# A change to a kernel

A Trainium2 kernel in raw Bass. Each change is traced through the code before it is run; then its result is given, and at the end why.

## The inputs

From the reference program:

~~~python
D_MODEL = 1024
BATCH = 1
SEQ = 512
DEPTH = 2
MIX_WIDTH = D_MODEL
ATTN_HEAD_DIM = 128
ATTN_HEADS = (MIX_WIDTH // 2) // ATTN_HEAD_DIM
ATTN_WIDTH = ATTN_HEADS * ATTN_HEAD_DIM
IDX_HEADS = 8
IDX_HEAD_DIM = 64
TOPK_MAX = 256
LRU_WIDTH = MIX_WIDTH - ATTN_WIDTH
LRU_BLOCKS = 8
LRU_BLOCK = LRU_WIDTH // LRU_BLOCKS
CONV_WIDTH = 4
LRU_C = 8.0
D_FF = 4 * D_MODEL
ROPE_THETA = 10000.0
Q_BLOCK = 128
LN_EPS = 1e-5
N_MOD = 6
SPLIT_SIZES = (ATTN_WIDTH, ATTN_WIDTH, ATTN_WIDTH,
               IDX_HEADS * IDX_HEAD_DIM, IDX_HEAD_DIM, IDX_HEADS,
               LRU_WIDTH, LRU_WIDTH)
IN_COLS = sum(SPLIT_SIZES)
kernel_name = "hymba_dsa_rglru_deepnorm_adaln"
~~~

The reference program's inputs, by name, type and shape:

~~~text
x: float32 [1, 512, 1024]
c: float32 [1, 1024]
positions: int32 [1, 512]
w_mod: float32 [2, 1024, 6144]
b_mod: float32 [2, 6144]
w_in: float32 [2, 1024, 3144]
conv_w: float32 [2, 4, 512]
conv_b: float32 [2, 512]
w_gate_a: float32 [2, 8, 64, 64]
b_gate_a: float32 [2, 512]
w_gate_x: float32 [2, 8, 64, 64]
b_gate_x: float32 [2, 512]
lru_lambda: float32 [2, 512]
g_attn_out: float32 [2, 512]
g_lru_out: float32 [2, 512]
w_out: float32 [2, 1024, 1024]
ln1_g: float32 [2, 1024]
ln1_b: float32 [2, 1024]
w_up: float32 [2, 1024, 4096]
w_down: float32 [2, 4096, 1024]
ln2_g: float32 [2, 1024]
ln2_b: float32 [2, 1024]
~~~

## The kernel

This version passes the check below. Parts that the changes do not touch are left out, as marked.

~~~python
import numpy as np
import concourse.bass as bass
from concourse import mybir
from contextlib import ExitStack
F32 = mybir.dt.float32
F32R = mybir.dt.float32r
I32 = mybir.dt.int32
ALU = mybir.AluOpType
ACT = mybir.ActivationFunctionType
AX_X = mybir.AxisListType.X
P = 128
DEPTH, D, T, DFF = 2, 1024, 512, 4096
DK = D // P
TT = T // P
HEADS, DH = 4, 128
IDX_HEADS, IDX_DH = 8, 64
# ... lines 17 to 19 left out
LT = LW // P
CONV = 4
LRU_C = 8.0
# ... lines 23 to 46 left out
VEC = {}
# ... lines 48 to 51 left out
    VEC[_name] = (_at, _n)
    _at += _n
NV = _at
# ... lines 55 to 57 left out
FIRST_STAGES = DK // 2
MOD_ROWS = LATE_PAIRS // 2
QUAD = 32
QUADS = P // QUAD
# ... lines 62 to 99 left out
def trunk_kernel(nc, A, out):
    ctx = ExitStack()
    with ctx:
        top = [(nc.sbuf_base + 63) // 64 * 64]
        def place(nbytes):
            at = top[0]
# ... lines 106 to 108 left out
        def sb(name, shape, dt=F32, at=None):
            n = 4 * int(np.prod(shape[1:]))
            return nc.alloc_sbuf_tensor_at(name, shape, dt, offset=place(n) if at is None else at)
        K2 = 4 * T
# ... lines 113 to 125 left out
        b_last = sb("b_last", [P, D], F32, a_at + 10 * K2)
        b_at = place(16 * K2)
        b_hi = sb("b_hi", [P, DK, T], F32R, b_at)
        b_lo = sb("b_lo", [P, DK, T], F32R, b_at + 8 * K2)
# ... lines 130 to 132 left out
        q = sb("q_rot", [P, HEADS, T], F32, b_at + 4 * K2)
        k = sb("k_rot", [P, HEADS, T], F32, b_at + 8 * K2)
        v = sb("v_tok", [P, TT, AW], F32, b_at + 12 * K2)
# ... lines 136 to 138 left out
        w_lo_at = place(8 * K2)
        w_lo = sb("w_lo", [P, PAIRS, 2, T], F32R, w_lo_at)
        kiwi_raw = sb("kiwi_raw", [P, DK, KIWI], F32, b_at + 12 * K2)
        kiwi_hi = sb("kiwi_hi", [P, DK, KIWI], F32R, b_at + 12 * K2 + 4 * DK * KIWI)
        kiwi_lo = sb("kiwi_lo", [P, DK, KIWI], F32R, b_at + 12 * K2 + 8 * DK * KIWI)
# ... lines 144 to 153 left out
        xc_at = place(4 * K2)
        xc = sb("xc", [P, LT, T], F32, xc_at)
        first_mod = [sb(f"first_mod{n}", [P, DK, 2 * P], F32, at) for n, at in enumerate(
            [mod_at, mod_at + 4 * K2, b_at + 8 * K2, b_at + 12 * K2, xr_at, xc_at, mod_at, mod_at + 4 * K2])]
        yg_at = place(4 * K2)
# ... lines 159 to 166 left out
        c_rows = sb("c_rows", [DK, P], F32, acc_at + 2 * K2)
        ln_s = sb("ln_s", [P, T], F32, acc_at)
        ln_q = sb("ln_q", [P, T], F32, acc_at + K2)
        causal = sb("causal", [P, TT * P])
        full_at = place(2 * K2)
        rel = sb("idx_rel", [P, 2, T], F32, full_at)
        probs_t = sb("probs_t", [P, 2, T], F32, full_at)
        full = sb("unsplit", [P, 2, T], F32, full_at)
        diag = sb("diag", [P, TT, P], F32, full_at)
        diag_l = sb("diag_lru", [P, TT, P], F32, yg_at)
        mod_rows = sb("mod_rows", [P, T], F32, yg_at + K2)
        at_full = sb("attn_full", [P, 2, T], F32, yg_at + 2 * K2)
        rope_at = place(4 * K2)
        ring = sb("turned_ring", [P, RING, T], F32, rope_at)
        relu = sb("ff_relu", [P, 2, T], F32, rope_at)
        ffsq = sb("ff_square", [P, 2, T], F32, rope_at + 2 * K2)
        attn_lo = sb("attn_lo", [P, HEADS, T], F32R, rope_at)
# ... lines 184 to 190 stand in the diff
        ident = sb("ident", [P, P])
        ones_d = sb("ones_d", [P, P])
        csil = sb("csil", [P, DK])
        csil_w = sb("csil_window", [P, DK, 2 * MOD_ROWS - 1])
# ... lines 195 to 206 left out
        spt = sb("spt", [P, 4, DEPTH, LT])
        negm, rsum, rinv = (small[:, n, :] for n in range(3))
        attn_ss, mix_var, mix_root = small[:, 3, 0:TT], small[:, 3, TT:TT + 2 * TT], stat[:, 4:6, :].rearrange("p a t -> p (a t)")
        banks = [ctx.enter_context(nc.psum_tensor(f"bank{b}", [P, T], F32)) for b in range(8)]
        def sem(name):
            return ctx.enter_context(nc.semaphore(name))
# ... lines 213 to 222 left out
        mod_used = sem("mod_used")
# ... lines 224 to 239 left out
        sq_ready = sem("squares_ready")
        ln_sq_s, ln_q_s, ln_s_s = sem("ln_squared"), sem("ln_q_added"), sem("ln_s_added")
        var_done, root_done = sem("var_done"), sem("root_done")
        diag_done = sem("diag_done")
# ... lines 244 to 250 stand in the diff
        p_pe, p_act, p_dve = sem("p_pe"), sem("p_act"), sem("p_dve")
        p_ang, p_sin = sem("p_angles"), sem("p_sines")
        y_turned = [sem(f"y_turned{b}") for b in range(8)]
        gb_in, y_centred, y_rooted, y_scaled, stored = (sem(n) for n in ("gb_in", "y_centred", "y_rooted", "y_scaled", "stored"))
# ... lines 255 to 261 left out
            def settle(self):
                if self.n:
                    self.eng.wait_ge(self.s, self.n)
# ... lines 265 to 269 left out
        def layers(eng, body):
            for l in range(DEPTH):
# ... lines 272 to 276 left out
        def vcol(name, j=0, n=1, src=vec):
            at, _ = VEC[name]
            return vec[:, at + j:at + j + n]
# ... lines 280 to 289 left out
        def pair_views(name, p):
# ... lines 291 to 293 left out
            for s in range(2):
                for head in range(2):
                    src = raw[:, p, s, :].rearrange("p (m head half d) -> p head m half d", m=4, head=2, half=2)[:, head]
                    hi, lo = (w[:, p, s, :].rearrange("p (m half head d) -> p head m half d", m=4, head=2, half=2)[:, head]
                              for w in (w_hi, w_lo))
                    pieces.append((src, hi, lo))
            return pieces
        block = ctx.enter_context(nc.Block())
        def load_first_mod(eng, s, half):
            col = half * D + s * 2 * P
            eng.dma_start(first_mod[2 * s + half][:, :, :], A["w_mod"][0, :, col:col + 2 * P]
                          .rearrange("(k p) n -> p k n", p=P)).then_inc(first_mod_in[2 * s + half], 16)
        @block.sync
        def _(sp):
            def load_pair(src, l, name, p, c=None):
                g = group_at(name, l, c)
                sp.wait_ge(lo_split, g * PAIRS + (p + 1))
                sp.sem_inc(loads_begun, 1)
                sp.dma_start(raw[:, p, :, :], src).then_inc(raw_in[p], 16)
            def load_in(l, name, p):
                load_pair(A["w_in"][l, 2 * p * P:(2 * p + 2) * P, COL[name]:COL[name] + T]
                          .rearrange("(k p) n -> p k n", p=P), l, name, p)
            for s in range(FIRST_STAGES):
# ... lines 317 to 322 stand in the diff
                    for p in range(PAIRS):
                        if l or name != "qi":
                            load_in(l, name, p)
                    if name == "qi":
                        sp.wait_ge(full_s[7], uses_before(7, "out13", l))
                        sp.wait_ge(mod_used, 4)
                        sp.sem_inc(loads_begun, 1)
                        sp.dma_start(kiwi_raw[:, :, :], A["w_in"][l, :, COL["kiwi"]:COL["kiwi"] + KIWI]
# ... lines 331 to 345 left out
                chunks(sp, l, chunk)
            layers(sp, layer)
            sp.wait_ge(full_s[7], uses_before(7, "up13", DEPTH - 1, NC - 1) + 1)
            for dst, name in ((g_last, "ln2_g"), (b_last, "ln2_b")):
                sp.dma_start(dst[:, :], A[name][DEPTH - 1:DEPTH, :].broadcast_to([P, D])).then_inc(gb_in, 16)
            def store(n, half):
                sp.dma_start(out[0, n * P:(n + 1) * P, half * T:(half + 1) * T],
                             ys[:, n, half * T:(half + 1) * T]).then_inc(stored, 16)
            for n in range(TT):
                sp.wait_ge(y_left, n + 1)
                store(n, 0)
                sp.wait_ge(y_right, n + 1)
                store(RIGHT_ORDER[n], 1)
            sp.wait_ge(stored, 16 * 2 * TT)
        @block.gpsimd
        def _(pool):
            gp = nc.gpsimd
            gp.memset(ident[:, :], 0.0).then_inc(p_const, 1)
            pool.wait_ge(p_const, 1)
            gp.affine_select(out=ident[:, :], in_=ident[:, :], compare_op=ALU.not_equal, fill=1.0, base=0,
                             pattern=[[-1, P]], channel_multiplier=1).then_inc(p_const, 1)
# ... lines 367 to 376 stand in the diff
            last_block = causal[:, (TT - 1) * P:]
            gp.affine_select(out=last_block, in_=last_block, compare_op=ALU.is_ge, fill=-BIG, base=0,
                             pattern=[[-1, P]], channel_multiplier=1).then_inc(p_const, 1)
            gp.memset(ones_d[:, :], 1.0 / D).then_inc(p_const, 1)
            gp.memset(blk[:, :, :, :], 0.0).then_inc(p_const, 1)
# ... lines 382 to 388 stand in the diff
                for g, name in enumerate(("w_gate_a", "w_gate_x")):
                    for par in range(2):
                        pool.dma_start(blk[64 * par:64 * par + 64, g, :, 64 * par:64 * par + 64],
                                       A[name][l, :, :, :].rearrange("(t two) c d -> two c t d", two=2)[par])\
# ... lines 393 to 402 left out
                for n in range(LATE_PAIRS):
                    pool.wait_ge(mod_used, l * MOD_PAIRS + (NEXT_PAIRS + n + 1 - MR))
# ... lines 405 to 412 left out
                def next_loads(c):
                    for n in range(2):
                        pool.wait_ge(mod_used, l * MOD_PAIRS + c * 2 + (NEXT_PAIRS + LATE_PAIRS + n + 1 - MR))
                        pool.dma_start(mod_raw[:, n, :, :], A["w_mod"][l + 1, :, bass.ds(c * T + 2 * n * P, 2 * P)]
                                       .rearrange("(k p) n -> p k n", p=P)).then_inc(mod_in[n], 16)
                def sums(at):
                    for m in range(1, DK - 1):
                        pool.wait_ge(ln_sq_s, at * DK + (m + 1))
                        if m > 1:
                            pool.wait_ge(ln_q_s, at * (DK - 2) + (1 + m))
                        gp.tensor_tensor(ln_q[:, :], ln_q[:, :], ln_sq[:, m % 2, :], ALU.add).then_inc(ln_q_s, 1)
                if l < DEPTH - 1:
                    next_loads(0)
                sums(l * 2)
                if l < DEPTH - 1:
# ... lines 428 to 436 left out
        def _(pe):
            mm = nc.tensor.matmul
            def turn(dst, src, idn):
                return nc.tensor.transpose(dst, src, idn)
# ... lines 441 to 450 stand in the diff
                    pe.wait_ge(first_rows_s, s)
                for half in range(2):
                    pe.wait_ge(first_mod_in[2 * s + half], 16)
                    for kk in range(DK):
                        at = kk % QUADS * QUAD
                        last = mm(banks[7][at:at + MOD_ROWS, half * 2 * P:(half + 1) * 2 * P],
                                  csil_w[:, kk, MOD_ROWS - 1:2 * MOD_ROWS - 1], first_mod[2 * s + half][:, kk, :],
                                  start=(half == 0 and kk < QUADS), stop=(half == 1 and kk >= DK - QUADS))
                    last.then_inc(mod_used, 1)
                pe.wait_ge(x_in[s], 16)
                for m in (2 * s, 2 * s + 1):
                    if s:
                        pe.wait_ge(x_scaled, m - 1)
                    for n in range(TT):
                        last = turn(banks[5 + m % 2][:, n * P:(n + 1) * P], xs[:, n, m * P:(m + 1) * P], ident[:, :])
                    last.then_inc(x_turned, 1)
            def first_cols(s):
                pe.wait_ge(first_rows_s, s + 1)
                for t in range(TT):
                    at = DK + s * TT + t
                    last = mm(banks[4][:, at:at + 1], first_rows[:, s % 2, t * P:(t + 1) * P], quad_rows[:, 0:1],
                              start=True, stop=True)
                last.then_inc(first_cols_s, 1)
            def summed_pair(col, tiles, count):
# ... lines 475 to 478 left out
                last.then_inc(mod_used, 1)
            def late_mod(l, n):
# ... lines 481 to 485 left out
                for kk in range(DK):
                    at = kk % QUADS * QUAD
                    o = banks[7][at:at + MOD_ROWS, n % 2 * 2 * P:(n % 2 + 1) * 2 * P]
                    last = mm(o, csil_w[:, kk, MOD_ROWS - 1 - row:2 * MOD_ROWS - 1 - row], mod_raw[:, n % MR, kk, :],
                              start=(n == 0 and kk < QUADS), stop=(n == LATE_PAIRS - 1 and kk >= DK - QUADS))
                last.then_inc(mod_used, 1)
# ... lines 492 to 564 left out
            def turn_left():
                for b in range(4):
                    pe.wait_ge(free_s[b], uses_before(b, f"down0{b}", DEPTH - 1, NC - 1) + 1)
                for n in range(TT):
                    turn_y(n, n, range(4)).then_inc(y_turned[n], 1)
            def last_norm(l, n):
                def add(col, src, first=False, stop=False):
                    for t in range(TT):
                        last = mm(banks[4][:, col + t:col + t + 1], src[:, t * P:(t + 1) * P], ones_d[:, 0:1],
# ... lines 574 to 593 left out
            def layer_norm(l, tail, n):
                def add(col, src, first=False, stop=False):
                    for t in range(TT):
                        last = mm(banks[4][:, col + t:col + t + 1], src[:, t * P:(t + 1) * P], ones_d[:, 0:1],
# ... lines 598 to 617 left out
            def layer(l):
# ... lines 619 to 621 left out
                    for t in range(TT):
                        last = mm(banks[7][:, t * MOD_ROWS:(t + 1) * MOD_ROWS], mod_rows[:, t * P:(t + 1) * P],
                                  quad_rows[:, :], start=True, stop=True)
                    last.then_inc(mods_turned, 1)
# ... lines 626 to 631 stand in the diff
                    pe.wait_ge(p_const, 9)
                    late_mod(l, 0)
                else:
                    group("qi", l, a_high, a_low, a_ready(l * 2 * DK), between={HALF: lambda: late_mod(l, 0)})
# ... lines 636 to 646 left out
                def turn_v(m):
                    def run():
                        pe.wait_ge(free_s[m], uses_before(m, f"v{m}", l) + 1)
                        pe.wait_ge(free_s[4], uses_before(4, f"vt{m}", l))
                        for n in range(TT):
                            last = turn(banks[4][:, n * P:(n + 1) * P], ring[:, ring_of("v", m), n * P:(n + 1) * P], ident[:, :])
                        last.then_inc(full_s[4], 1)
                    return run
                def turn_wi():
                    pe.wait_ge(free_s[4], uses_before(4, "kiwi", l) + 1)
                    pe.wait_ge(free_s[4], uses_before(4, "wi", l))
                    for n in range(TT):
                        last = turn(banks[4][:, n * IDX_HEADS:(n + 1) * IDX_HEADS],
                                    ring[64:64 + IDX_HEADS, ring_of("kiwi"), n * P:(n + 1) * P],
                                    ident[64:64 + IDX_HEADS, 64:64 + IDX_HEADS])
# ... lines 662 to 737 left out
                def turn_tile(i):
                    def run():
                        b = 5 + i % 2
                        pe.wait_ge(root_diag_s, l * TT + (i + 1))
                        pe.wait_ge(free_s[b], uses_before(b, f"at{i}", l))
# ... lines 743 to 755 left out
                def chunk(l, c, last):
# ... lines 757 to 759 left out
                    if l < DEPTH - 1:
# ... lines 761 to 764 left out
                    group("down1", l, b_high, b_low, nothing, c, spaced=last, between={HALF: turn_left} if last and l == DEPTH - 1 else None,
                          mods_before=l * (NC + 1) + c + 3 if l < DEPTH - 1 else None)
                chunks(pe, l, chunk)
                if l < DEPTH - 1:
# ... lines 769 to 773 left out
        def _(act):
            af = nc.scalar.activation
            act.dma_start(c_rows[:, :], A["c"].rearrange("b (t p) -> (b t) p", p=P)).then_inc(p_in_c, 16)
            for name, (at, n) in VEC.items():
                src = A[name]
                if name == "conv_w":
# ... lines 780 to 799 stand in the diff
                if p < PAIRS - 1:
                    act.wait_ge(pair_used, g * (PAIRS - 1) + (p + 1))
                elif name == "qi":
                    act.wait_ge(full_s[7], uses_before(7, "out13", l))
# ... lines 804 to 810 left out
                for src, hi, _ in pair_views(name, p):
                    last = af(hi, src, ACT.Copy)
                last.then_inc(hi_split, 1)
            def a_tile(l, blk, kk):
# ... lines 815 to 818 left out
                if kk:
                    af(full[:, kk % 2, :], x[:, kk, :], ACT.Identity, bias=b, scale=g)
                af(a_hi[:, kk, :], x[:, kk, :], ACT.Identity, bias=b, scale=g).then_inc(a_hi_s, 1)
            def first_stage(s):
                act.wait_ge(mod_used, 2 * s + 2)
                if s >= 2:
                    act.wait_ge(first_cols_s, s - 1)
                af(first_rows[:, s % 2, :], banks[7][:, :], ACT.Copy).then_inc(first_rows_s, 1)
                split_hi("qi", 0, s)
                act.wait_ge(first_gains, 2 * s + 2)
                for kk in (2 * s, 2 * s + 1):
                    src, g, b = banks[5 + kk % 2][:, :], gains[:, 0, kk:kk + 1], gains[:, 1, kk:kk + 1]
                    act.wait_ge(x_turned, kk + 1)
                    act.wait_ge(a_lo_s, kk + 1)
                    af(full[:, kk % 2, :], src, ACT.Identity, bias=b, scale=g)
                    af(a_hi[:, kk, :], src, ACT.Identity, bias=b, scale=g).then_inc(a_hi_s, 1)
                for kk in (2 * s, 2 * s + 1):
                    af(x[:, kk, :], banks[5 + kk % 2][:, :], ACT.Copy, scale=ALPHA).then_inc(x_scaled, 1)
            def scale_residual(blk):
                for kk in range(DK):
                    af(x[:, kk, :], x[:, kk, :], ACT.Identity, bias=gains[:, 4 * blk + 3, kk:kk + 1],
                       scale=gains[:, 4 * blk + 2, kk:kk + 1]).then_inc(x_scaled, 1)
# ... lines 841 to 852 left out
            def root(n):
                act.wait_ge(var_done, n)
                af(stat[:, 2, :], stat[:, 2, :], ACT.Sqrt).then_inc(root_done, 1)
            def layer(l):
# ... lines 857 to 862 stand in the diff
                                af(dst[:, :], ang[:, src, :], ACT.Sin).then_inc(p_sin, 1)
                else:
                    act.wait_ge(gains_ready, l * 2 + 1)
                    for kk in range(DK):
# ... lines 867 to 872 left out
                af(kiwi_hi[:, :, :], kiwi_raw[:, :, :], ACT.Copy).then_inc(kiwi_hi_s, 1)
# ... lines 874 to 888 left out
                def rope_tile(name, dst, m, scale=1.0):
                    r = ring_of(name, m)
                    act.wait_ge(full_s[m], uses_before(m, f"{name}{m}", l) + 1)
                    af(dst, banks[m][:, :], ACT.Copy, scale=scale)
                    ring_free(name, m)
                    af(ring[0:64, r, :], banks[m][64:P, :], ACT.Copy, scale=scale)
                    af(ring[64:P, r, :], banks[m][0:64, :], ACT.Copy, scale=scale).then_inc(free_s[m], 1)
# ... lines 896 to 903 left out
                af(ring[0:KIWI, ring_of("kiwi"), :], banks[4][0:KIWI, :], ACT.Copy)
                af(ring[0:32, ring_of("kiwi_swapped"), :], banks[4][32:64, :], ACT.Copy)
                af(ring[32:64, ring_of("kiwi_swapped"), :], banks[4][0:32, :], ACT.Copy).then_inc(free_s[4], 1)
                def xr_out():
                    for m in range(LT):
                        act.wait_ge(full_s[m], uses_before(m, f"xr{m}", l) + 1)
                        af(xr[:, m, CONV - 1:], banks[m][:, :], ACT.Copy).then_inc(free_s[m], 1)
# ... lines 911 to 921 left out
                af(wi[:, :, :].rearrange("p t h -> p (t h)"), banks[4][:, 0:TT * IDX_HEADS], ACT.Copy,
                   scale=IDX_HEADS ** -0.5).then_inc(free_s[4], 1)
# ... lines 924 to 933 left out
                def v_out_first():
                    for m in range(HEADS):
                        ring_free("v", m)
                        act.wait_ge(full_s[m], uses_before(m, f"v{m}", l) + 1)
                        af(ring[:, ring_of("v", m), :], banks[m][:, :], ACT.Copy).then_inc(free_s[m], 1)
                def vt_out(m):
                    act.wait_ge(full_s[4], uses_before(4, f"vt{m}", l) + 1)
                    af(v[:, :, m * DH:(m + 1) * DH], banks[4][:, :].rearrange("p (t d) -> p t d", t=TT),
                       ACT.Copy).then_inc(free_s[4], 1)
# ... lines 943 to 975 left out
                def decay(m):
                    act.wait_ge(free_s[4], uses_before(4, f"gr{m}", l) + 1)
                    af(lru_a[:, m, :], th[:, m, :], ACT.Exp, scale=neg_sp[:, m:m + 1]).then_inc(decay_done, 1)
                    act.wait_ge(decay_done, l * LT + (m + 1))
                    af(th[:, m, :], th[:, m, :], ACT.Tanh, scale=vcol("lru_lambda", m)).then_inc(lru_exp, 1)
# ... lines 981 to 989 left out
                def probs_turned(u):
# ... lines 991 to 1000 left out
                    af(probs_t[:, u % 2, 0:n], banks[b][:, 0:n], ACT.Copy).then_inc(free_s[b], 1)
# ... lines 1002 to 1027 left out
                def lru_high(m):
                    act.wait_ge(m_full, l * LT + (m + 2))
                    af(lru_hi[:, m, :], xc[:, m, :], ACT.Copy).then_inc(b_hi_s, 1)
                def attn_high(i):
                    b = 5 + i % 2
                    act.wait_ge(free_s[b], uses_before(b, f"at{i}", l) + 1)
                    af(attn_hi[:, :, i * P:(i + 1) * P], by_head(at_full[:, i % 2, :]), ACT.Copy).then_inc(b_hi_s, 1)
# ... lines 1035 to 1041 left out
                act.wait_ge(mod_used, l * MOD_PAIRS + (NEXT_PAIRS + LATE_PAIRS))
                af(mod_rows[:, :], banks[7][:, :], ACT.Copy).then_inc(mod_rows_s, 1)
# ... lines 1044 to 1060 left out
                def chunk(l, c, last):
                    def hidden(j):
                        def hi(t):
# ... lines 1064 to 1066 left out
                            af(b_hi[:, t, :], ffsq[:, t % 2, :], ACT.Copy).then_inc(b_hi_s, 1)
# ... lines 1068 to 1083 left out
                    else:
                        base = l * 2 + 1
                        slot(l, "down1", lambda: ln_squares(l, base, range(4), "down0", c), c)
                        if l < DEPTH - 1:
# ... lines 1088 to 1094 left out
            for n in RIGHT_ORDER:
                b = 4 + n
                act.wait_ge(y_turned[b], 1)
                af(banks[b][:, :], banks[b][:, :], ACT.Identity, bias=stat[:, 4, n:n + 1],
                   scale=stat[:, 3, n:n + 1]).then_inc(y_centred, 1)
        @block.vector
        def _(ve):
            v_ = nc.vector
            step = Chain(ve, dve_step)
            tt, ts, stt = v_.tensor_tensor, v_.tensor_scalar, v_.scalar_tensor_tensor
# ... lines 1105 to 1113 left out
            step(v_.memset(csil_w[:, :, :], 0.0))
            step(v_.memset(banks[7][:, :], 0.0))
            step.settle()
            ve.wait_ge(p_const, 2)
            step(tt(quad_rows[:, :], ident[:, 0:MOD_ROWS], ident[:, QUAD:QUAD + MOD_ROWS], ALU.add))
            for j in range(2, QUADS):
                step.settle()
                step(tt(quad_rows[:, :], quad_rows[:, :], ident[:, j * QUAD:j * QUAD + MOD_ROWS], ALU.add))
            step.settle()
            ve.wait_ge(p_sin, 1)
            tt(csil[:, :], csil[:, :], banks[4][:, 0:DK], ALU.mult).then_inc(p_dve, 1)
# ... lines 1125 to 1153 stand in the diff
                step.settle()
                fold_gains(0, modn[:, 0:DK], modn[:, DK:2 * DK], g_prev, b_prev)
            def fold_gains(blk, shift, scale, g, b):
                G, B, RG, RB = (gains[:, 4 * blk + n, :] for n in range(4))
                step(ts(RG, g, ALPHA, None, ALU.mult))
                step(ts(RB, b, ALPHA, None, ALU.mult))
                step(stt(G, scale, 1.0, g, ALU.add, ALU.mult))
                step(stt(B, scale, 1.0, b, ALU.add, ALU.mult))
                step.settle()
                tt(B, B, shift, ALU.add).then_inc(gains_ready, 1)
            def weigh(tiles):
                step(ts(tiles[:, 0, :], tiles[:, 0, :], csil_d[:, 0:1], None, ALU.mult))
                for kk in range(1, DK):
                    step.settle()
                    ins = stt(tiles[:, 0, :], tiles[:, kk, :], csil_d[:, kk:kk + 1], tiles[:, 0, :], ALU.mult, ALU.add)
# ... lines 1169 to 1172 left out
            def angles_turns():
                ve.wait_ge(p_in_pos, 32)
                step(v_.tensor_copy(posf[:, :], pos[:, :]))
                step.settle()
                for n in range(2):
                    step(ts(ang[:, n, :], posf[:, :], freq[:, n:n + 1], None, ALU.mult))
                step.settle()
                for n in range(2):
                    step(ts(ang[:, 2 + n, :], ang[:, n, :], 1.0 / (2 * np.pi), ROUND, ALU.mult, ALU.add))
                step.settle()
                for n in range(2):
                    step(ts(ang[:, 2 + n, :], ang[:, 2 + n, :], -ROUND, None, ALU.add))
            def angles_reduced():
                for part in TWO_PI:
                    step.settle()
                    for n in range(2):
                        step(stt(ang[:, n, :], ang[:, 2 + n, :], -part, ang[:, n, :], ALU.mult, ALU.add))
                step.settle()
                for n in range(2):
                    step(ts(ang[:, n, :], ang[:, n, :], PI_IN, -PI_IN, ALU.min, ALU.max))
                step.settle()
                for n in range(2):
                    step(stt(ang[:, 2 + n, :], ang[:, n, :], -1.0, ang[:, n, :], ALU.mult, ALU.min))
                step.settle()
                for n in range(2):
                    step(ts(ang[:, 2 + n, :], ang[:, 2 + n, :], float(np.pi / 2), None, ALU.add))
                step.settle()
                ve.sem_inc(p_ang, 1)
            def split_lo(name, l, p, c=None):
# ... lines 1202 to 1205 left out
                for src, hi, lo in pair_views(name, p):
                    last = tt(lo, src, hi.bitcast(F32), ALU.subtract)
                last.then_inc(lo_split, 1)
            def center(kk):
                step(tt(x[:, kk, :], x[:, kk, :], banks[5][:, :], ALU.subtract))
            def norm_tile(kk):
                step.settle()
                tt(x[:, kk, :], x[:, kk, :], banks[4][:, :], ALU.mult).then_inc(xn_ready, 1)
# ... lines 1214 to 1236 left out
            def a_lo_tile(l, blk, kk):
                ve.wait_ge(a_hi_s, l * 2 * DK + (blk * DK + kk + 1))
                tt(a_lo[:, kk, :], full[:, kk % 2, :], a_hi[:, kk, :].bitcast(F32), ALU.subtract).then_inc(a_lo_s, 1)
            def first_stage(s):
                at, _ = VEC["b_mod"]
                col = DK + s * TT
                ve.wait_ge(first_cols_s, s + 1)
                tt(gains[:, 1, 2 * s:2 * s + 2], banks[4][:, col:col + 2], vecs[:, 0, at + 2 * s:at + 2 * s + 2],
                   ALU.add).then_inc(first_gains, 1)
                stt(gains[:, 0, 2 * s:2 * s + 2], banks[4][:, col + 2:col + 4], 1.0,
                    vecs[:, 0, at + DK + 2 * s:at + DK + 2 * s + 2], ALU.add, ALU.add).then_inc(first_gains, 1)
# ... lines 1248 to 1250 left out
            def ln_stats(l, tail, n):
                ve.wait_ge(full_s[4], uses_before(4, "sums" + tail, l) + 1)
                v_.tensor_copy(stat[:, 0:2, :].rearrange("p a t -> p (a t)"), banks[4][:, 0:2 * TT]).then_inc(free_s[4], 1)
                ve.wait_ge(free_s[4], uses_before(4, "sums" + tail, l) + 1)
                step(tt(stat[:, 2, :], stat[:, 0, :], stat[:, 0, :], ALU.mult))
                step.settle()
                step(tt(stat[:, 2, :], stat[:, 1, :], stat[:, 2, :], ALU.subtract))
                step.settle()
                ts(stat[:, 2, :], stat[:, 2, :], 0.0, LN_EPS, ALU.max, ALU.add).then_inc(var_done, 1)
                ve.wait_ge(root_done, n)
                step(v_.reciprocal(stat[:, 3, :], stat[:, 2, :]))
                step.settle()
                stt(diag[:, :, :], ident[:, :].unsqueeze(1).broadcast_to([P, TT, P]), float(D),
# ... lines 1264 to 1268 left out
            def residual(l, name, m, gate, c=None):
                b = bank_set(name) + m % 4
                ve.wait_ge(full_s[b], uses_before(b, f"{name}{m % 4}", l, c) + 1)
                stt(x[:, m, :], banks[b][:, :], mods[:, gate * DK + m:gate * DK + m + 1], x[:, m, :],
                    ALU.mult, ALU.add).then_inc(free_s[b], 1)
            def ln_sum(l, name, m, c=None):
                b = bank_set(name) + m % 4
                ve.wait_ge(free_s[b], uses_before(b, f"{name}{m % 4}", l, c) + 1)
                if m == 0:
                    step(v_.tensor_copy(ln_s[:, :], x[:, 0, :]))
                else:
                    step.settle()
                    ins = tt(ln_s[:, :], ln_s[:, :], x[:, m, :], ALU.add)
# ... lines 1282 to 1293 left out
            def layer(l):
                if l == 0:
                    ve.wait_ge(p_act, 1)
                    first_stage(0)
                    angles_turns()
# ... lines 1299 to 1304 stand in the diff
                    ve.wait_ge(p_const, 9)
                    step.restart()
                else:
                    norms(l, 0, lambda n: split_lo("qi", l, n + 2), (3, 5))
                step(v_.memset(xr[:, :, 0:CONV - 1], 0.0))
                step(v_.tensor_copy(vec[:, :], vecs[:, l, 0:NV]))
                ve.wait_ge(kiwi_hi_s, l + 1)
                tt(kiwi_lo[:, :, :], kiwi_raw[:, :, :], kiwi_hi[:, :, :].bitcast(F32), ALU.subtract).then_inc(kiwi_lo_s, 1)
                step.settle()
                step(ts(neg_sp[:, :], vcol("lru_lambda", 0, LT), -1.0, None, ALU.mult))
                step.settle()
                ve.sem_inc(vec_ready, 1)
                def rope(name, m, dst, cos, sin):
                    swapped = ring[:, ring_of(name, m), :]
                    ve.wait_ge(free_s[m], uses_before(m, f"{name}{m}", l) + 1)
                    step(tt(swapped, swapped, sin[:, :], ALU.mult))
                    step(tt(dst, dst, cos[:, :], ALU.mult))
                    step.settle()
                    tt(dst, dst, swapped, ALU.add).then_inc(rope_done, 1)
# ... lines 1324 to 1329 left out
                step(tt(straight[0:64], straight[0:64], cos_i[0:64, :], ALU.mult))
                step(tt(swapped[0:64], swapped[0:64], sin_i[0:64, :], ALU.mult))
                step.settle()
                tt(ki_a[0:32, :], straight[0:32], swapped[0:32], ALU.add)
                tt(ki_b[32:64, :], straight[0:32], swapped[0:32], ALU.add)
                tt(ki_a[64:96, :], straight[32:64], swapped[32:64], ALU.subtract)
                tt(ki_b[96:P, :], straight[32:64], swapped[32:64], ALU.subtract).then_inc(rope_done, 1)
                def idx_add(i, heads):
                    if (i, heads[0]) == IDX[0]:
                        ve.wait_ge(free_s[4], uses_before(4, "wi", l) + 1)
                    for h in heads:
# ... lines 1341 to 1346 left out
                        stt(acc_of(i), rel[:, u % 2, 0:n], wi[:, i, h:h + 1],
# ... lines 1348 to 1350 left out
                def topk(upto):
                    for r in range(rounds[0], upto):
# ... lines 1353 to 1358 left out
                        step(v_.max(best[:, :], acc_of(i)))
                        step.settle()
                        step(v_.match_replace(acc_of(i), best[:, :], acc_of(i), TAKEN))
                        if r % per == per - 1:
                            step.settle()
                            ts(mask_of(i), acc_of(i), TAKEN, -MASKED, ALU.not_equal, ALU.mult).then_inc(mask_ready, 1)
                    rounds[0] = max(rounds[0], upto)
                def masks():
# ... lines 1367 to 1369 left out
                    ts(mask_0[:, :], causal[:, (TT - 1) * P:], -BIG, -MASKED, ALU.is_equal, ALU.mult).then_inc(mask_ready, 1)
                def conv(m):
# ... lines 1372 to 1374 left out
                    for j in range(CONV):
                        w = vcol("conv_w", j * LT + m)
                        src = xr[:, m, j:j + T]
# ... lines 1378 to 1408 left out
                def lru_input(m):
# ... lines 1410 to 1414 left out
                    stt(th[:, m, :], lru_a2[:, m, :], 1.0, th[:, m, :], ALU.add, ALU.mult).then_inc(lru_m, 1)
                def lru_scan(m):
# ... lines 1417 to 1421 left out
                    tt(xc[:, m, :], gi[:, m, :], yg[:, m, :], ALU.mult).then_inc(lru_out, 1)
# ... lines 1423 to 1437 left out
                def row_max(u):
# ... lines 1439 to 1441 left out
                    v_.reduce_max(negm[:, u:u + 1], banks[b][:, 0:(i + 1) * P], AX_X, negate=True).then_inc(attn_max, 1)
# ... lines 1443 to 1477 left out
                def token_diag(i):
                    if i >= 2:
                        ve.wait_ge(full_s[5 + i % 2], uses_before(5 + i % 2, f"at{i - 2}", l) + 1)
                    ts(root_diag[:, i % 2, :], ident[:, :], mix_root[:, TT + i:TT + i + 1], None, ALU.mult).then_inc(root_diag_s, 1)
                def lru_merge(m):
                    ve.wait_ge(full_s[4], uses_before(4, "lrb", l) + 1)
                    stt(xc[:, m, :], xc[:, m, :], vcol("g_lru_out", m), banks[4][:, :], ALU.mult, ALU.mult).then_inc(m_full, 1)
                def lru_low(m):
                    ve.wait_ge(b_hi_s, l * (5 * DK) + (m + 1))
                    tt(lru_lo[:, m, :], xc[:, m, :], lru_hi[:, m, :].bitcast(F32), ALU.subtract).then_inc(b_lo_s, 1)
                def attn_merge(i):
# ... lines 1489 to 1491 left out
                    ve.wait_ge(full_s[b], uses_before(b, f"at{i}", l) + 1)
# ... lines 1493 to 1528 left out
                def late_mods():
                    at, _ = VEC["b_mod"]
                    ve.wait_ge(mods_turned, l + 1)
                    tt(mods[:, MODS_NEXT:].rearrange("p (r t) -> p r t", t=TT),
                       banks[7][:, 0:MODS_LATE].rearrange("p (t r) -> p r t", t=TT),
                       vec[:, at + MODS_NEXT:at + 6 * DK].rearrange("p (r t) -> p r t", t=TT), ALU.add).then_inc(mods_out, 1)
# ... lines 1535 to 1552 left out
                def chunk(l, c, last):
                    def hidden(j):
                        b0 = l * (5 * DK) + c * DK + DK
                        def lo(t):
                            ve.wait_ge(b_hi_s, b0 + (t + 1))
                            tt(b_lo[:, t, :], ffsq[:, t % 2, :], b_hi[:, t, :].bitcast(F32), ALU.subtract).then_inc(b_lo_s, 1)
                        def run():
                            for m in range(4):
# ... lines 1561 to 1565 left out
                                tt(ffsq[:, t % 2, :], relu[:, t % 2, :], relu[:, t % 2, :], ALU.mult).then_inc(ff_sq, 1)
# ... lines 1567 to 1582 left out
                    def next_mods():
                        ve.wait_ge(mod_used, l * MOD_PAIRS + c * 2 + (NEXT_PAIRS + LATE_PAIRS + 2))
                        v_.tensor_copy(modn[:, bass.ds(c * TT, TT)], banks[7][:, 0:TT]).then_inc(mods_out, 1)
# ... lines 1586 to 1614 left out
            v_.tensor_copy(stat[:, 0:2, :].rearrange("p a t -> p (a t)"), banks[4][:, 0:2 * TT]).then_inc(free_s[4], 1)
# ... lines 1616 to 1620 left out
            ts(stat[:, 2, :], stat[:, 2, :], 0.0, LN_EPS, ALU.max, ALU.add).then_inc(var_done, 1)
# ... lines 1622 to 1625 left out
            def left_scale(n):
                step.settle()
                stt(ys[:, n, 0:T], banks[n][:, :], stat[:, 3, n:n + 1], b_last[:, 0:T], ALU.mult, ALU.add).then_inc(y_left, 1)
            def right_scale(k):
                n = RIGHT_ORDER[k]
                ve.wait_ge(y_centred, k + 1)
                tt(ys[:, n, T:2 * T], banks[4 + n][:, :], g_last[:, T:2 * T], ALU.mult).then_inc(y_scaled, 1)
# ... lines 1633 to 1636 left out
            stt(stat[:, 4, :], stat[:, 0, :], -1.0, stat[:, 3, :], ALU.mult, ALU.mult).then_inc(y_rooted, 1)
# ... lines 1638 to 1668 left out
~~~

## The check

Each version is built for the chip and then run in the instruction-level simulator with its race detector on. The run must end, and the outputs must be finite and agree with the reference within bounds. A version can fail by a data race, a semaphore race, a deadlock, NaN or inf, wrong values, a read of memory that it has not written, or a refusal by the build. The simulator fills memory that was never written with NaN and refuses most reads of bytes that still belong to an earlier tile. The race detector takes semaphore waits and drains, with what follows from them, as order. Queue order serves between TensorE's matmuls and transposes, except in the row-tile case below; on another engine it does not order a compute instruction's write after an earlier compute instruction's read, whatever the distance. It also counts as data races, when nothing orders them, two engines on one PSUM bank and 32-partition quadrant, reads included; two matmuls from different row tiles of one tiling mode into one bank and quadrant; and two Pool instructions in which different Q7 cores both read or both write the same 16 partitions, the cores being counted from each operand's start partition. A wait on an engine's compute instruction covers its earlier compute instructions. Most reads of SBUF or PSUM bytes last written under another tensor's name are refused, padding included.

## Change 1, to the kernel above

~~~diff
--- before.py
+++ after.py
@@ -184,7 +184,7 @@
         pos = sb("positions_b", [P, T], I32, rope_at)
         turns_i = sb("turns_i", [P, T], I32, rope_at + K2)
         posf = sb("positions_f", [P, T], F32, rope_at + 2 * K2)
-        stage = sb("vec_rows", [P, DEPTH, P], F32, full_at)
+        stage = sb("vec_rows", [P, DEPTH, P], F32, w_lo_at + 6 * K2)
         blk = sb("gate_blocks", [P, 2, LT, P])
         vecs = sb("vecs", [P, DEPTH, P])
         vec = sb("vec", [P, NV])
@@ -244,7 +244,7 @@
         loads_begun, turns_begun = sem("loads_begun"), sem("turns_begun")
         gains_ready, vec_ready = sem("gains_ready"), sem("vec_ready")
         dve_step = sem("dve_step")
-        p_in_c, p_in_small, p_in_pos, p_const = sem("p_in_c"), sem("p_in_small"), sem("p_in_pos"), sem("p_const")
+        p_in_c, p_in_b, p_b, p_in_small, p_in_pos, p_const = sem("p_in_c"), sem("p_in_b_mod"), sem("p_b_mod_turned"), sem("p_in_small"), sem("p_in_pos"), sem("p_const")
         x_in = [sem(f"x_in{s}") for s in range(FIRST_STAGES)]
         p_c, x_turned = sem("p_c_turned"), sem("x_turned")
         first_rows_s, first_cols_s, first_gains = sem("first_rows_out"), sem("first_cols_turned"), sem("first_gains")
@@ -317,6 +317,9 @@
                 if s == FIRST_STAGES - 1:
                     sp.wait_ge(mod_used, 1)
                 load_first_mod(sp, s, 0)
+                if s == FIRST_STAGES - 1:
+                    sp.wait_ge(mod_used, 2)
+                load_first_mod(sp, s, 1)
                 load_in(0, "qi", s)
             def layer(l):
                 for name in PRE[:6]:
@@ -367,10 +370,7 @@
             def load_stage(s):
                 pool.dma_start(xs[:, :, s * 2 * P:(s + 1) * 2 * P], A["x"][0, :, s * 2 * P:(s + 1) * 2 * P]
                                .rearrange("(n p) d -> p n d", p=P)).then_inc(x_in[s], 16)
-                if s == FIRST_STAGES - 1:
-                    pool.wait_ge(mod_used, 2)
-                load_first_mod(pool, s, 1)
-            for s in range(FIRST_STAGES - 1):
+            for s in range(FIRST_STAGES):
                 load_stage(s)
             gp.memset(causal[:, :], 0.0).then_inc(p_const, 1)
             pool.wait_ge(p_const, 3)
@@ -382,7 +382,6 @@
             gp.memset(ki_a[:, :], 0.0).then_inc(p_const, 1)
             gp.memset(ki_b[:, :], 0.0).then_inc(p_const, 1)
             gp.memset(eps[:, :], LN_EPS).then_inc(p_const, 1)
-            load_stage(FIRST_STAGES - 1)
             pool.wait_ge(p_const, 9)
             def layer(l):
                 pool.wait_ge(full_s[7], uses_before(7, "out13", l))
@@ -441,10 +440,13 @@
             pe.wait_ge(p_const, 2)
             pe.wait_ge(p_in_c, 16)
             turn(banks[4][:, 0:DK], c_rows[:, :], ident[0:DK, 0:DK]).then_inc(p_c, 1)
-            pe.wait_ge(p_in_small, 16 * len(VEC))
-            for l in range(DEPTH):
-                last = turn(banks[0][:, l * P:l * P + NV], stage[0:NV, l, :], ident[0:NV, 0:NV])
-            last.then_inc(p_pe, 1)
+            pe.wait_ge(p_in_b, 16)
+            turn(banks[1][:, 0:6 * DK], stage[0:6 * DK, 0, :], ident[0:6 * DK, 0:6 * DK]).then_inc(p_b, 1)
+            def turn_vectors():
+                pe.wait_ge(p_in_small, 16 * (len(VEC) - 1))
+                for l in range(DEPTH):
+                    last = turn(banks[0][:, l * P:l * P + NV], stage[0:NV, l, :], ident[0:NV, 0:NV])
+                last.then_inc(p_pe, 1)
             def first_strips(s):
                 pe.wait_ge(p_dve, 2)
                 if s:
@@ -626,6 +628,8 @@
                 if l == 0:
                     first_strips(0)
                     first_cols(0)
+                    turn_vectors()
+                    pe.wait_ge(p_act, 2)
                     group("qi", l, a_high, a_low, a_ready(l * 2 * DK), between={
                         at: (lambda f, s: lambda: f(s))(f, s) for s in range(1, FIRST_STAGES)
                         for at, f in ((8 * s - 8, first_strips), (8 * s - 6, first_cols))})
@@ -780,20 +784,25 @@
                     src = src.rearrange("l j (t p) -> (j t) l p", p=P)
                 else:
                     src = src.rearrange("l (t p) -> t l p", p=P)
-                act.dma_start(stage[at:at + n, :, :], src).then_inc(p_in_small, 16)
+                act.dma_start(stage[at:at + n, :, :], src).then_inc(p_in_b if name == "b_mod" else p_in_small, 16)
             act.dma_start(pos[:, :], A["positions"][0:1, :].broadcast_to([P, T])).then_inc(p_in_pos, 16)
             act.dma_start(freq[:, :], A["freq"]).then_inc(p_in_pos, 16)
             act.wait_ge(p_c, 1)
             af(csil[:, :], banks[4][:, 0:DK], ACT.Sigmoid).then_inc(p_sin, 1)
-            act.wait_ge(p_pe, 1)
-            for l in range(DEPTH):
-                last = af(vecs[:, l, 0:NV], banks[0][:, l * P:l * P + NV], ACT.Copy)
-            last.then_inc(p_act, 1)
-            act.wait_ge(p_act, 1)
-            at, n = VEC["lru_lambda"]
-            af(spt[:, 0, :, :], vecs[:, :, at:at + n], ACT.Abs).then_inc(p_sin, 1)
-            act.wait_ge(p_sin, 2)
-            af(spt[:, 0, :, :], spt[:, 0, :, :], ACT.Exp, scale=-1.0).then_inc(p_sin, 1)
+            act.wait_ge(p_b, 1)
+            af(vecs[:, 0, 0:6 * DK], banks[1][:, 0:6 * DK], ACT.Copy).then_inc(p_act, 1)
+            def vectors_out():
+                act.wait_ge(p_pe, 1)
+                act.wait_ge(first_gains, 2)
+                for l in range(DEPTH):
+                    last = af(vecs[:, l, 0:NV], banks[0][:, l * P:l * P + NV], ACT.Copy)
+                last.then_inc(p_act, 1)
+            def lambdas():
+                act.wait_ge(p_act, 2)
+                at, n = VEC["lru_lambda"]
+                af(spt[:, 0, :, :], vecs[:, :, at:at + n], ACT.Abs).then_inc(p_sin, 1)
+                act.wait_ge(p_sin, 2)
+                af(spt[:, 0, :, :], spt[:, 0, :, :], ACT.Exp, scale=-1.0).then_inc(p_sin, 1)
             def split_hi(name, l, p, c=None):
                 g = group_at(name, l, c)
                 act.wait_ge(raw_in[p], 16 * (g + 1))
@@ -857,6 +866,10 @@
                 if l == 0:
                     for s in range(FIRST_STAGES):
                         first_stage(s)
+                        if s == 0:
+                            vectors_out()
+                        if s == 1:
+                            lambdas()
                         if s == 2:
                             act.wait_ge(p_ang, 1)
                             for dst, src in ((sin_m, 0), (sin_i, 1), (cos_m, 2), (cos_i, 3)):
@@ -1125,29 +1138,30 @@
             ve.wait_ge(p_dve, 1)
             v_.tensor_copy(csil_w[:, :, MOD_ROWS - 1], csil[:, :]).then_inc(p_dve, 1)
             step(ts(csil_d[:, :], csil[:, :], float(D), None, ALU.mult))
-            ve.wait_ge(p_sin, 3)
-            e, z, z2, s_ = (spt[:, n, :, :] for n in range(4))
-            at, n = VEC["lru_lambda"]
-            lam = vecs[:, :, at:at + n]
-            step(ts(z, e, 2.0, None, ALU.add))
-            step.settle()
-            step(v_.reciprocal(z, z))
-            step.settle()
-            step(tt(z, z, e, ALU.mult))
-            step.settle()
-            step(tt(z2, z, z, ALU.mult))
-            step.settle()
-            step(ts(s_, z2, 1.0 / 17, None, ALU.mult))
-            for odd in range(15, 1, -2):
-                step.settle()
-                step(stt(s_, s_, 1.0 / odd, z2, ALU.add, ALU.mult))
-            step.settle()
-            step(stt(s_, s_, 1.0, z, ALU.add, ALU.mult))
-            step(ts(lam, lam, -1.0, 0.0, ALU.mult, ALU.max))
-            step.settle()
-            step(stt(lam, s_, 2.0, lam, ALU.mult, ALU.add))
-            step.settle()
-            step(ts(lam, lam, LRU_C, None, ALU.mult))
+            def lambdas():
+                ve.wait_ge(p_sin, 3)
+                e, z, z2, s_ = (spt[:, n, :, :] for n in range(4))
+                at, n = VEC["lru_lambda"]
+                lam = vecs[:, :, at:at + n]
+                step(ts(z, e, 2.0, None, ALU.add))
+                step.settle()
+                step(v_.reciprocal(z, z))
+                step.settle()
+                step(tt(z, z, e, ALU.mult))
+                step.settle()
+                step(tt(z2, z, z, ALU.mult))
+                step.settle()
+                step(ts(s_, z2, 1.0 / 17, None, ALU.mult))
+                for odd in range(15, 1, -2):
+                    step.settle()
+                    step(stt(s_, s_, 1.0 / odd, z2, ALU.add, ALU.mult))
+                step.settle()
+                step(stt(s_, s_, 1.0, z, ALU.add, ALU.mult))
+                step(ts(lam, lam, -1.0, 0.0, ALU.mult, ALU.max))
+                step.settle()
+                step(stt(lam, s_, 2.0, lam, ALU.mult, ALU.add))
+                step.settle()
+                step(ts(lam, lam, LRU_C, None, ALU.mult))
             def next_gains(l_next, g_prev, b_prev):
                 at, _ = VEC["b_mod"]
                 step(tt(modn[:, :], modn[:, :], vecs[:, l_next, at:at + MODS_NEXT], ALU.add))
@@ -1299,6 +1313,7 @@
                     first_stage(1)
                     angles_reduced()
                     first_stage(2)
+                    lambdas()
                     first_stage(3)
                     ve.sem_inc(mods_out, 1)
                     ve.sem_inc(gains_ready, 1)
~~~

### Trace

1. Hunks in order.
 - `stage` moves from `full_at` to `w_lo_at + 6 * K2`.
 - Semaphores `p_in_b` and `p_b` are added.
 - SP takes over the odd `first_mod` loads, with a wait of `mod_used` 2 before the last.
 - Pool loses those loads and that wait, and issues all four `load_stage` calls before `causal`; the later call goes.
 - PE turns the `b_mod` rows alone into bank 1, and turns all vectors later (`turn_vectors`, bank 0) with a new wait `p_act` 2.
 - ACT sends the `b_mod` DMA to `p_in_b`, copies `vecs[:, 0, 0:48]` early, and defers the full copy and the Abs/Exp to after stages 0 and 1.
 - DVE's softplus block becomes `lambdas()`, called after `first_stage(2)`.

2. Bytes of `stage`. K2 = 2048, and one pair of `w_lo` is 2·512·4 = 4096 bytes, so offset 12288 is the start of pair 3. `stage` takes 2·128·4 = 1024 bytes of it. Does DVE's write of pair 3 overtake PE's reading of `stage`? ACT's `split_hi("qi", 0, s)` stands in `first_stage(s)`; the DVE counterpart lies in left-out lines 1248 to 1250, but `split_lo` waits for a matching split, so pair 3 belongs to s = 3. On DVE `lambdas()` precedes `first_stage(3)` and waits `p_sin` 3. That is ACT's Exp, behind `p_act` 2, behind the copy that waited `p_pe` 1, which is the last transpose of `stage`. The chain orders the read before the write. Other names over that part of `w_lo` early on may stand in left-out lines 113 to 166; none is printed.

3. Why the move matters: ACT's `first_stage(0)` writes `full` before `turn_vectors` need have run. With `stage` at the old place that would collide; at the new one the two are disjoint.

4. DMA counts. One DMA increments `p_in_b` to 16, and PE waits 16. The others give 16·(len(VEC)−1), which is exactly what `turn_vectors` waits for. Both waits are for full totals, as the Trainium skill's DMA page demands of a completion semaphore.

5. Rows 0 to 47. `stage[0:6 * DK, 0, :]` holds b_mod only if VEC puts it first. The order stands in left-out lines 48 to 51. Its length is 6·DK, since `late_mods` reads `at+MODS_NEXT:at+6 * DK`. The printed lines show no contrary offset. The transpose itself is legal: 48 partitions in, 128 by 48 out, identity 48 by 48, SBUF to PSUM.

6. Prologue trip. PE: c turn, `p_c`, wait `p_in_b`, turn, `p_b`. ACT: sigmoid with `p_sin` 1, wait `p_b` 1, copy, `p_act` 1. DVE: `p_sin` 1, then `p_dve` 1 and 2, then in layer 0 `p_act` 1. PE's `first_strips(0)` needs `p_dve` 2, which no longer waits on anything late. No cycle so far.

7. Does the new `pe.wait_ge(p_act, 2)` close a cycle? ACT reaches `vectors_out` after `first_stage(0)`, which waits `mod_used` 2, `first_gains` 2 and `x_turned` 1 and 2. PE has issued strips 0 and columns 0 by then. DVE's `first_stage(0)` needs `first_cols_s` 1, also issued. `turn_vectors` needs only DMAs, so `p_pe` arrives. The ACT waits on `a_lo_s` of kk+1 = 1 and 2 look one or two too high; the same pattern shows in SP's `lo_split` wait of p+1 for the first load, so both counters begin with a credit for free buffers, given in unprinted lines. With two buffers in `full`, tile kk reuses tile kk−2, which fits a credit of 2. Nothing there depends on PE's group.

8. Overwrite of `vecs`. `vectors_out` rewrites `vecs[:, 0, 0:48]`, which DVE's `first_stage(0)` reads. Two `first_gains` increments, one on each reading instruction, come before; ACT waits 2. The earlier ACT copy of the same bytes is ordered too, since DVE read it behind `p_act` 1.
 DVE's `first_stage(1)` reads the rewritten bytes. It waits `first_cols_s` 2; PE's `first_cols(1)` waits `first_rows_s` 2; that ACT instruction follows `vectors_out`, and a wait on a compute instruction covers its engine's earlier compute instructions. For s = 2 and 3 the same path holds.

9. PSUM banks. Bank 0 is written by `turn_vectors` and read by ACT; the `qi` group follows `p_act` 2 on PE. Bank 1 is read by ACT before `p_act` 1, so the group's write there is behind it too. Strips use 5, 6 and 7, columns use 4. No two engines meet on bank 0 or 1.

10. `p_sin`. Increments are sigmoid 1, Abs 2, Exp 3, then the Sins at s = 2. All are ACT's, in one queue. ACT's `lambdas` comes at s = 1, before the Sins, so DVE's 3 means Exp. Abs waits `p_act` 2, Exp waits `p_sin` 2. Order on DVE is stage 1, `angles_reduced`, stage 2, `lambdas`, stage 3; ACT's `p_ang` wait after its stage 2 is met before DVE's `lambdas`. DVE's `p_sin` 3 needs only ACT work up to stage 1. No cycle.

11. The last `lam` write in DVE's `lambdas` now has less after it before `tensor_copy(vec, vecs[:, l, 0:NV])`. Is it settled? `step.restart()` is unprinted. Independently, `first_stage(3)` increments `first_gains` to 8 on later DVE instructions; ACT waits 8 before its `a_hi` tiles 6 and 7, and DVE's `a_lo_tile` waits for those by `a_hi_s`. That carries the `lam` write to completion before the copy. `csil_d`, formerly followed by the block's settles, still meets settles in `angles_turns`.

12. SP. For s = 0 to 2 both halves load at once, as before but from one queue. At s = 3, `mod_used` 1 frees `mod_at`, and `mod_used` 2 frees `mod_at + 4 * K2`, which `first_mod[7]` reuses from `first_mod[1]`. PE increments these in `first_strips(0)`, needing of SP's loads only `first_mod[0]` and `[1]`, already issued. Each load has its own semaphore, so none shares a count.

13. Pool. The x load of stage 3 had no wait in front of it even before; its own `x_in[3]` guards PE. Its columns are a quarter of each row of `xs`; whether a later Pool memset shares those bytes rests on left-out placements. Pool's lost wait on `mod_used` 2 leaves the `mod_raw` loads, which have their own later `mod_used` waits. `p_const` still counts to 9.

14. Weighing. No printed line leads to a failure. The riskiest new access is `stage` lying in pair 3 of `w_lo`, closed by `ve.wait_ge(p_sin, 3)` before `first_stage(3)`. Next is the second write of `vecs`, closed by `act.wait_ge(first_gains, 2)`. Remaining doubt lies in the unseen VEC order and aliases over `w_lo`. The forecast is a pass.

Verdict before the run: it passes the check (chance of passing: 84 in 100).

### Result

The version passed the check. It also gave the right result on a Trainium2 chip.

## Why change 1 passed

A near version read memory that it had not written, or went out of bounds:

~~~text
RuntimeError: Attempt to read data for sbuf tensor unsplit_110 (id: 67) accessed memory that's potentially conflicting with
  - vec_rows_122 (line 111, 
~~~

From that version to this one:

~~~diff
--- before.py
+++ after.py
@@ -185,5 +185,5 @@
         turns_i = sb("turns_i", [P, T], I32, rope_at + K2)
         posf = sb("positions_f", [P, T], F32, rope_at + 2 * K2)
-        stage = sb("vec_rows", [P, DEPTH, P], F32, full_at)
+        stage = sb("vec_rows", [P, DEPTH, P], F32, w_lo_at + 6 * K2)
         blk = sb("gate_blocks", [P, 2, LT, P])
         vecs = sb("vecs", [P, DEPTH, P])
~~~

The easiest place to break was the staging buffer `stage`. The change delays the transposes that read it: `turn_vectors()` now stands after `first_cols(0)`, while ACT's `first_stage(0)` already writes `full` with `af(full[:, kk % 2, :], src, ACT.Identity, bias=b, scale=g)`. At the old address `full_at`, `vec_rows` and `unsplit` share bytes.

The near version differs only in that address. Its message refuses a read of `unsplit` because of a conflict with `vec_rows`. The rule comes from the check: most reads of SBUF or PSUM bytes last written under another tensor's name are refused. The refused read is of `unsplit`, so by that rule the last writer was probably a late DMA into `stage`: of those DMAs, only the one for `b_mod` is now waited for on the printed path to ACT's write of `full`, where PE used to wait for all of them. The truncated message does not name the instruction; likely it is DVE's `tt(a_lo[:, kk, :], full[:, kk % 2, :], ...)`.

In the passing version `stage = sb("vec_rows", [P, DEPTH, P], F32, w_lo_at + 6 * K2)` lies at pair 3 of `w_lo`, whose first split likely comes at stage 3. By then the reads are over: DVE's `lambdas()` stands before `first_stage(3)`, and its `ve.wait_ge(p_sin, 3)` follows ACT's Exp, `p_act` 2, the copy, `p_pe` 1 and so the last transpose. Before the change PE read `stage` ahead of `p_act` 1, for which DVE waited before its `first_stage(0)`, which lets ACT write `full`.

The trace in hindsight. Steps 2 and 3 decided it: step 3 names the collision at the old address, which the near version's message bears out, and step 2 closes the new address through `p_sin` 3. Its offset recounts: 6 · 2048 = 12288 = 3 · 4096, and `stage` takes 1024 bytes. Step 13 is false in saying that the x load of stage 3 had no wait in front of it before: it stood behind `pool.wait_ge(p_const, 3)` in Pool's queue, and the change moves it ahead of that wait. Step 6's "no longer" is loose, since `p_dve` 2 stood ahead of the `p_sin` 3 wait in the old code too. Neither slip bears on the verdict. Step 2 rested on the unprinted `split_lo` call of DVE's `first_stage`, step 5 on the unprinted order of `VEC`, step 7 on an unseen credit for `a_lo_s`, and step 13 on unprinted placements. The pass shows no fault at those places in the simulated run; the correct chip run is separate evidence that the result was right there.

To carry over. When a change delays the readers of a staging buffer that shares an address with another tensor, check which tensor is next written there and whether a wait chain still puts the last load into the buffer and the last delayed read before that write.
